# A change to a kernel

A Trainium2 kernel in raw Bass. Each change is traced through the code before it is run; then its result is given, and at the end why.

## The inputs

From the reference program:

~~~python
D_MODEL = 2048
BATCH = 1
SEQ = 256
DEPTH = 1
GRID_W = 64
N_META = 16
EPS = 1e-6
NEG_INF = -1e30
NA_HEADS = 8
NA_HEAD_DIM = 128
NA_WIN_ROWS = 8
NA_WIN_COLS = 16
NA_COL_BLOCK = 16
NA_KEY_COLS = NA_COL_BLOCK + NA_WIN_COLS
MLA_HEADS = 8
MLA_Q_RANK = 512
MLA_KV_RANK = 256
MLA_NOPE_DIM = 128
MLA_ROPE_DIM = 64
MLA_V_DIM = 128
MLA_QK_DIM = MLA_NOPE_DIM + MLA_ROPE_DIM
ROPE_THETA = 10000.0
Q_BLOCK = 128
D_FF = 5632
CONV_W = 3
NA_WIDTH = NA_HEADS * NA_HEAD_DIM
MLA_WIDTH = MLA_HEADS * MLA_V_DIM
D_MIX = NA_WIDTH + MLA_WIDTH
IN_COLS = 3 * NA_WIDTH + MLA_Q_RANK + MLA_KV_RANK + MLA_ROPE_DIM
IN_SPLITS = [NA_WIDTH, 2 * NA_WIDTH, 3 * NA_WIDTH, 3 * NA_WIDTH + MLA_Q_RANK, 3 * NA_WIDTH + MLA_Q_RANK + MLA_KV_RANK]
HEAD_DIM = 128
MOBA_HEADS = 8
MOBA_BLOCK = 256
MOBA_TOPK = 3
MOBA_Q_CHUNK = 32
SB_HEADS = 8
SB_Q_BLOCK = 128
POOL_WINDOWS = (2, 4, 8, 16)
POOL_GROUPS = len(POOL_WINDOWS)
POOL_GROUP = 256
POOL_WIDTH = POOL_GROUP * POOL_GROUPS
N_BRANCH = 3
def setup_inputs(seed=0):
    out = dict(first_inputs(seed))
    for name, value in second_inputs(seed + 1).items():
        if name != "x":
            out[name + "_2"] = value
    return out
def setup_inputs(seed=0):
    import zlib
    import numpy as np
    out = dict(_drawn_inputs(seed))
    spreads = {}
    factors = {'conv_b': 8.0,
     'norm_mix_2': 6.208,
     'norm_ffn_2': 17.829,
     'pool_scale_2': 8.0,
     'norm_final_2': 7.919,
     'rel_bias_2': 4.884}
    for name, (base, spread) in spreads.items():
        noise = np.random.default_rng([zlib.crc32(name.encode()), seed]).standard_normal(out[name].shape)
        drawn = base * np.exp(spread * noise) if base else spread * noise
        out[name] = __import__('jax').numpy.asarray(drawn.astype(out[name].dtype))
    for name, factor in factors.items():
        out[name] = (out[name] * factor).astype(out[name].dtype)
    return out
~~~

## The kernel

This version passes the check below. Parts that the changes do not touch are left out, as marked.

~~~python
from contextlib import ExitStack
import numpy as np
import concourse.bass as bass
from concourse import mybir
F32 = mybir.dt.float32
F32R = mybir.dt.float32r
ACT = mybir.ActivationFunctionType
ALU = mybir.AluOpType
AX_X = mybir.AxisListType.X
P = 128
D = 2048
DB = D // P
META = 16
SEQ = 256
L = META + SEQ
Q0 = META - 2
NQ = L - Q0
QT = 3
QR = NQ // QT
KR = -(-L // 3)
KR2 = L - 2 * KR
LN_EXP = "natural_log_exp_and_others"
HEADS = 8
EPS = 1e-6
NEG = -1e30
FF = 5632
FFB = FF // P
GRID = 64
ROWS = SEQ // GRID
RPR, RPW = 15, 2 * GRID - 1
ROPE = 64
CQB, CKVB = 4, 2
MLA_QK = 192
WINDOWS = (2, 4, 8, 16)
DISTS = 2 * SEQ - 1
COPIES = 32
BUCKETS = 32
GC = 512
CE = 1024
RING = 4
WARM = 7
AHEAD = 2
CD = DB // 2
CF = FFB // 2
CH = HEADS // 2
VEC_SIZES = dict(mix_g=DB, ffn_g=DB, conv_w=3 * FFB, conv_b=FFB, cq_g=CQB, ckv_g=CKVB, na_q_g=1,
                 na_k_g=1, q_nope_g=1, q_rope_g=1, k_nope_g=1, k_rope_g=1, out_g=DB, mix2_g=DB,
                 ffn2_g=DB, final_g=DB, pool_scale=HEADS)
VEC = {name: sum(list(VEC_SIZES.values())[:i]) for i, name in enumerate(VEC_SIZES)}
NVEC = sum(VEC_SIZES.values())
class At:
    def __init__(self, n=0, g=0):
        self.n, self.g = n, g
    def past(self, chunks, groups):
        return At(self.n + chunks, self.g + groups)
class Turn:
    def __init__(self, at, i, chunks, groups):
        assert chunks % RING == 0
        self.first, self.i, self.chunks, self.groups = at, i, chunks, groups
def chunks_behind(at, j=0):
    return at.n + j if isinstance(at, At) else at.i * at.chunks + (at.first.n + j)
def groups_behind(at, per, j=0):
    return at.g * per + j if isinstance(at, At) else at.i * (at.groups * per) + (at.first.g * per + j)
def shifted(at, chunks, groups):
    if isinstance(at, At):
        return at.past(chunks, groups)
    return Turn(at.first.past(chunks, groups), at.i, at.chunks, at.groups)
def slot_of(at, j):
    return (at.n + j if isinstance(at, At) else at.first.n + j) % RING
def loads_of_slot(at, j):
    if isinstance(at, At):
        return (at.n + j) // RING + 1
    return at.i * (at.chunks // RING) + ((at.first.n + j) // RING + 1)
def build(nc, hT, wts, vecs, ident, ones, tril, triu, cos_sin, rp, meta_b, na_mask, relT, onehot,
          neg, inv_count, out):
    NCH = wts.shape[0]
    dist_dram = nc.dram_tensor("distances", (COPIES, HEADS, DISTS + 1), F32, kind="Internal").ap()
    with ExitStack() as ctx:
        def sb(name, shape, dt=F32):
            return ctx.enter_context(nc.sbuf_tensor(name, shape, dt))
        def sem(name):
            return ctx.enter_context(nc.semaphore(name))
# ... lines 83 to 100 left out
        BIG = 90496
        arena = (nc.sbuf_usable_end - BIG) // 32 * 32
        assert nc.sbuf_base <= arena
        def at(name, offset, shape, dt=F32):
            return nc.alloc_sbuf_tensor_at(name, shape, dt, offset=arena + offset)
# ... lines 106 to 114 left out
        mixbh = at("mixbh", 65280, [P, HEADS, L], F32R)
        mixbl = at("mixbl", 47872, [P, HEADS, L], F32R)
# ... lines 117 to 129 left out
        oq = at("oq", T0, [P, 4, NQ])
# ... lines 131 to 158 left out
        SBN = 3 * P
# ... lines 160 to 174 left out
        acc = ctx.enter_context(nc.psum_tensor("acc", [P, 4, 512], F32))
        aux = ctx.enter_context(nc.psum_tensor("aux", [P, 4, 512], F32))
# ... lines 177 to 181 left out
        block_done = sem("block_done")
        bank_free = sem("bank_free")
# ... lines 184 to 201 left out
        STEPS = ("sqn", "sq", "sqa", "vc", "sums", "rs", "qk", "vtp", "vt", "scores", "sx", "exp", "p", "pt", "ptc", "ptd", "pv", "out", "done")
        S = {k: {s: sem(f"{k}_{s}") for s in STEPS} for k in ("na", "mla", "moba")}
        SB = {s: sem(f"sb_{s}") for s in ("copy", "z", "v", "zs", "ln", "sp", "cum", "u", "exp", "a", "pv", "out", "done")}
        class Att:
            def __init__(self, kind, rows, tiles, keys, key_rows, scale, sx, pt, vt, osq, small, ss):
                self.sx, self.pt, self.vt, self.osq, self.small, self.ss = sx, pt, vt, osq, small, ss
                self.kind, self.rows, self.tiles, self.keys, self.scale = kind, rows, tiles, keys, scale
                self.nq = rows * tiles
                self.kt = [(k // key_rows, k, min(key_rows, keys - k)) for k in range(0, keys, key_rows)]
                self.s = S[kind]
        NA = Att("na", QR, QT, L, KR, float(P) ** -0.5, sx_na, pt_na, vt_na, osq_na, small_na, ss_na)
        MLA = Att("mla", QR, QT, L, KR, float(MLA_QK) ** -0.5, sx, pt, vt, osq, small, ss)
        MOBA = Att("moba", P, SEQ // P, SEQ, P, float(P) ** -0.5, sx, pt, vt, osq, small, ss)
        AT_CQ = At()
        AT_CKV = AT_CQ.past(CD, 1)
        AT_QUP = AT_CKV.past(CD, 1)
        AT_KVUP = AT_QUP.past(6, 3)
        AT_QKV = AT_KVUP.past(4, 4)
        AT_OUTB = AT_QKV.past(6 * CD, 6)
        AT_OUTA = AT_OUTB.past(4 * CH, 4)
        AT_FFN = AT_OUTA.past(4 * CH, 4)
        AT_DOWN = AT_FFN.past(11 * 2 * CD, 22)
        AT_IN2 = AT_DOWN.past(4 * CF, 4)
        AT_IN2S = AT_IN2.past(6 * CD, 6)
        AT_MERGEA = AT_IN2S.past(8 * CD, 8)
        AT_POOL = AT_MERGEA.past(4 * (CD + CH), 8)
        AT_MERGE = AT_POOL.past(2, 2)
# ... lines 229 to 231 left out
        AT_END = AT_DOWN2.past(4 * CF, 4)
        assert nc.sbuf_base <= arena
        assert AT_END.n + RING == NCH
        NCONST = 3 * 16
        NA_DMAS = 7
        MOBA_LOADS = 2 * (P // COPIES) * 16
        def flat(ap):
            return ap.rearrange("p e n -> p (e n)")
# ... lines 240 to 242 left out
            def load(n, slot):
                sp.dma_start(raw[:, slot, :], wts[bass.ds(n, 1)].rearrange("c p f -> p (c f)"))\
                    .then_inc(raw_landed[slot], 16)
            sp.dma_start(vec[:], vecs).then_inc(vec_landed, 16)
            def load_h(q):
                sp.dma_start(h[:, 4 * q:4 * q + 4, :], hT[:, 4 * q:4 * q + 4, :]).then_inc(h_landed[q], 16)
# ... lines 249 to 269 left out
        def _(pool):
# ... lines 271 to 282 left out
            with pool.Fori(0, HEADS) as i:
# ... lines 284 to 296 left out
                pool.wait_ge(bias_landed, i * (16 * NA_DMAS) + 16 * NA_DMAS)
                pool.tensor_tensor(bias[0:QR], bias[0:QR], mask_s[0:QR], ALU.add).then_inc(bias_masked, 1)
            pool.wait_ge(dist_stored, 16)
            pool.wait_ge(chunk_used, AT_IN2.n + 1)
# ... lines 301 to 312 left out
            def then(ins):
                steps[0] += 1
                ins.then_inc(pool_step, 1)
                pool.wait_ge(pool_step, steps[0])
# ... lines 317 to 333 left out
        def _(act):
            def high_part(at, j):
                j += AHEAD
                act.wait_ge(raw_landed[slot_of(at, j)], loads_of_slot(at, j) * 16)
                if not (isinstance(at, At) and at.n + j < RING):
                    act.wait_ge(chunk_used, chunks_behind(at, j - RING + 1))
                act.activation(whi[:, slot_of(at, j), :], raw[:, slot_of(at, j), :], ACT.Copy).then_inc(hi_ready, 1)
            def high_parts(at, count, first=0):
                for j in range(first, count):
                    high_part(at, j)
            def inv_rms(dst, src, n_features, wait, wait_n, done):
                act.wait_ge(wait, wait_n)
                act.activation(dst, src, ACT.Ln, scale=1.0 / n_features, bias=eps_s[:, 0:1])
                act.drain()
                act.activation(dst, dst, ACT.Exp, scale=-0.5).then_inc(done, 1)
            def residual(at, b0, gain, cols, dst_cols, chunks, first=0, ahead=False):
                high_parts(at, chunks, first)
                if ahead:
                    high_part(shifted(at, chunks, 1), 0)
                for ob in range(4):
                    act.wait_ge(bank_free, groups_behind(at, 4, 4 + ob + 1))
                    if gain is not None:
                        act.activation(xh[:, bass.ds(b0 + ob, 1), dst_cols], h[:, bass.ds(b0 + ob, 1), cols],
                                       ACT.Copy, scale=vec[:, bass.ds(b0 + (VEC[gain] + ob), 1)])\
                            .then_inc(xh_ready, 1)
                n = cols.stop - cols.start
                act.activation(quad_b[:, :, 0:n], h[:, bass.ds(b0, 4), cols], ACT.Square).then_inc(sq_ready, 1)
            def exponentials(a, hd):
                act.wait_ge(a.s["sx"], hd + 1)
                src, scale = (aux, a.scale) if a is MLA else (a.sx, 1.0)
                for t in range(a.tiles):
                    last = act.activation(a.sx[0:a.rows, t, 0:a.keys], src[0:a.rows, t, 0:a.keys], ACT.Exp,
                                          bias=a.small[0:a.rows, 0, t:t + 1], scale=scale,
                                          accum_out=a.small[0:a.rows, 1, t:t + 1])
                last.then_inc(a.s["exp"], 1)
            def copy_transposed(a, hd):
                act.wait_ge(a.s["pt"], hd + 1)
                r = a.kt[0][2]
                act.activation(a.pt[0:r, 0:2, 0:a.nq], aux[0:r, 0:2, 0:a.nq], ACT.Copy).then_inc(a.s["ptc"], 1)
            def copy_values_transposed(a):
                act.activation(flat(a.vt[0:KR, 0:2, :]), aux[0:KR, 3, 0:2 * P], ACT.Copy)
                act.activation(a.vt[0:KR2, 2, :], aux[0:KR2, 3, 2 * P:3 * P], ACT.Copy).then_inc(a.s["vt"], 1)
            def outputs(a, hd, dst, gain):
                act.wait_ge(a.s["pv"], hd + 1)
                act.activation(flat(dst[:, bass.ds(hd, 1), 0:NQ]), aux[:, 3, 0:NQ], ACT.Copy,
                               scale=vec[:, bass.ds(hd + gain, 1)])
                act.activation(a.osq[:], aux[:, 3, 0:NQ], ACT.Square).then_inc(a.s["out"], 1)
            def mla_squares(hd):
                act.activation(sq2[:, 0, :], flat(qnope[:, bass.ds(hd, 1), :]), ACT.Square)
                act.activation(sq2[:, 1, :], flat(knope[:, bass.ds(hd, 1), :]), ACT.Square).then_inc(MLA.s["sqn"], 1)
                act.activation(vc[:], flat(vmla[:, bass.ds(hd, 1), :]), ACT.Copy)
            def mla_rope_squares(hd):
                act.activation(sqr[:], flat(qrope[:, bass.ds(hd, 1), :]), ACT.Square)
                act.activation(qg[:], flat(qrope[:, bass.ds(hd, 1), :]), ACT.Copy,
                               scale=vec[0:ROPE, VEC["q_rope_g"]:VEC["q_rope_g"] + 1]).then_inc(MLA.s["sq"], 1)
            def na_squares(hd):
                act.wait_ge(bank_free, 4 + 4 * (AT_QKV.g + 3 * (hd // 4) + 2))
                act.activation(sq2_na[:], qkv[:, 0:2 * HEADS, :].rearrange("p (s e) n -> p s e n", e=HEADS)
                               [:, :, hd, :], ACT.Square).then_inc(NA.s["sq"], 1)
            def na_values(hd):
                act.wait_ge(bank_free, 4 + 4 * (AT_QKV.g + 3 * (hd // 4) + 3))
                act.activation(vc_na[:], qkv[:, 2 * HEADS + hd, :], ACT.Copy).then_inc(NA.s["vc"], 1)
# ... lines 396 to 413 left out
            def latent(at, k0, blocks, gain, c0):
                act.wait_ge(bank_free, groups_behind(at, 4, 4 + 4))
                for k in range(blocks):
                    act.activation(lath[:, k0 + k, c0:L], quad_a[:, k, c0:L], ACT.Copy,
                                   scale=vec[:, gain + k:gain + k + 1])
                return act.activation(quad_b[:, 0:blocks, c0:L], quad_a[:, 0:blocks, c0:L], ACT.Square)
            high_parts(AT_CKV, 2)
            latent(AT_CQ, 0, CQB, VEC["cq_g"], Q0).then_inc(lat_hi, 1)
            high_parts(AT_CKV, 4, 2)
            inv_rms(rs_a[:, Q0:L], aux[:, 3, Q0:L], CQB * P, lat_sum, 1, lat_rs)
# ... lines 424 to 500 left out
            def norm_in_first_group(at, k, done=0):
                high_parts(at, CD - 1, done)
                inv_rms(rstd[:], aux[:, 3, 0:L], D, ss_sum, k, rs_ready)
                high_part(at, CD - 1)
            def ffn(start, turn0, k, before_silu):
                def turn(at, i, first):
                    norm_in_first_group(at, k, 1) if first else high_parts(at, CD)
                    high_parts(shifted(at, CD, 1), before_silu)
                    act.wait_ge(silu_in, i + (turn0 + 1))
                    act.activation(quad_b[:, :, 0:SEQ], quad_b[:, :, 0:SEQ], ACT.Silu).then_inc(silu_out, 1)
                    high_parts(shifted(at, CD, 1), CD, before_silu)
                    act.wait_ge(bank_free, groups_behind(at, 4, 4 + 8))
                    act.activation(acth[:, bass.ds(i * 4, 4), :], quad_a[:, :, 0:SEQ], ACT.Copy).then_inc(act_hi, 1)
                turn(start, 0, True)
                with act.Fori(1, 11) as i:
                    turn(Turn(start, i, 2 * CD, 2), i, False)
# ... lines 517 to 543 left out
            def gate(at):
                act.wait_ge(bank_free, groups_behind(at, 4, 4 + 4))
                act.activation(quad_a[:, :, 0:SEQ], quad_a[:, :, 0:SEQ], ACT.Sigmoid).then_inc(gate_out, 1)
# ... lines 547 to 601 left out
            def times_final_g(b):
                act.activation(h[:, b, META:L], h[:, b, META:L], ACT.Copy,
                               scale=vec[:, VEC["final_g"] + b:VEC["final_g"] + b + 1]).then_inc(hg_ready, 1)
# ... lines 605 to 619 left out
        def _(dve):
            def low_part(at, j):
                j += AHEAD
                dve.wait_ge(hi_ready, chunks_behind(at, j + 1))
                dve.tensor_tensor(wlo[:, slot_of(at, j), :], raw[:, slot_of(at, j), :],
                                  whi[:, slot_of(at, j), :].bitcast(F32), ALU.subtract).then_inc(lo_ready, 1)
            def low_parts(at, count, first=0):
                for j in range(first, count):
                    low_part(at, j)
            def wait_block(at, chunks, ob):
                if ob < 3:
                    dve.wait_ge(block_done, groups_behind(at, 3, ob + 1))
                else:
                    dve.wait_ge(chunk_used, chunks_behind(at, chunks))
            def times_rms(at, chunks, dst, cols, scale=None, rows=P):
                scale = rstd if scale is None else scale
                n = cols.stop - cols.start
                for ob in range(4):
                    wait_block(at, chunks, ob)
                    dve.tensor_tensor(dst(ob), acc[0:rows, ob, 0:n], scale[0:rows, cols], ALU.mult)\
                        .then_inc(bank_free, 1)
            def add_squares(n):
                for ob in range(4):
                    if ob:
                        dve.drain()
                    last = dve.tensor_tensor(ss[:, L - n:L], ss[:, L - n:L], quad_b[:, ob, 0:n], ALU.add)
                return last
            def residual(at, b0, chunks, gain, cols, dst_cols, xh0, sq0, scale=None, first=0, ahead=False):
                low_parts(at, chunks, first)
                n = cols.stop - cols.start
                for ob in range(4):
# ... lines 651 to 656 left out
                    hb = flat(h[:, bass.ds(b0 + ob, 1), cols])
                    dve.tensor_tensor(hb, src, hb, ALU.add).then_inc(bank_free, 1)
                if ahead:
                    low_part(shifted(at, chunks, 1), 0)
# ... lines 661 to 672 left out
            def scaled_scores(a, hd, bias=None, bias_ready=None):
                R, T, K = a.rows, a.tiles, a.keys
                dve.wait_ge(a.s["scores"], hd + 1)
                if bias is None:
                    dve.tensor_reduce(a.small[0:R, 3, 0:T], aux[0:R, 0:T, 0:K], AX_X, ALU.max, negate=True)
                    dve.drain()
                    dve.tensor_scalar(a.small[0:R, 0, 0:T], a.small[0:R, 3, 0:T], a.scale, None, ALU.mult)\
                        .then_inc(a.s["sx"], 1)
                    return
                dve.wait_ge(*bias_ready)
                dve.scalar_tensor_tensor(a.sx[0:R, 0:T, 0:K], aux[0:R, 0:T, 0:K], a.scale, bias[0:R, 0:T, 0:K],
                                         ALU.mult, ALU.add).then_inc(bias_free, 1)
                dve.drain()
                dve.tensor_reduce(a.small[0:R, 0, 0:T], a.sx[0:R, 0:T, 0:K], AX_X, ALU.max, negate=True)\
                    .then_inc(a.s["sx"], 1)
            def probabilities(a, hd):
                R, T, K = a.rows, a.tiles, a.keys
                dve.wait_ge(a.s["exp"], hd + 1)
                dve.reciprocal(a.small[0:R, 2, 0:T], a.small[0:R, 1, 0:T])
                dve.drain()
                for t in range(T):
                    last = dve.tensor_scalar(a.sx[0:R, t, 0:K], a.sx[0:R, t, 0:K], a.small[0:R, 2, t:t + 1], None,
                                             ALU.mult)
                last.then_inc(a.s["p"], 1)
            def copy_transposed(a, hd):
                dve.wait_ge(a.s["pt"], hd + 1)
                dve.tensor_copy(a.pt[0:KR2, 2, 0:a.nq], aux[0:KR2, 2, 0:a.nq]).then_inc(a.s["ptd"], 1)
            def outputs(a, hd, hi, lo, gain):
                dve.wait_ge(a.s["out"], hd + 1)
                dve.scalar_tensor_tensor(flat(lo[:, bass.ds(hd, 1), 0:NQ]), aux[:, 3, 0:NQ], vec[:, bass.ds(hd + gain, 1)],
                                         flat(hi[:, bass.ds(hd, 1), 0:NQ]).bitcast(F32), ALU.mult, ALU.subtract)
                dve.tensor_tensor(a.ss[:, Q0:L], a.ss[:, Q0:L], a.osq[:], ALU.add).then_inc(a.s["done"], 1)
            def rotated(dst, src):
                dve.drain()
                dve.tensor_tensor(dst[0:ROPE // 2], src[ROPE // 2:ROPE], sin_s[ROPE // 2:ROPE], ALU.mult)
                dve.tensor_tensor(dst[ROPE // 2:ROPE], src[0:ROPE // 2], sin_s[0:ROPE // 2], ALU.mult)
                dve.drain()
                dve.tensor_tensor(src, src, cos_s, ALU.mult)
                dve.drain()
                dve.tensor_tensor(dst, dst, src, ALU.add)
            def add_key_rope_squares(hd):
                dve.wait_ge(MLA.s["sqn"], hd + 1)
                dve.tensor_tensor(sq2[0:ROPE, 1, :], sq2[0:ROPE, 1, :], kpe_sq, ALU.add)
            def add_query_rope_squares(hd):
                dve.wait_ge(MLA.s["sq"], hd + 1)
                dve.tensor_tensor(sq2[0:ROPE, 0, :], sq2[0:ROPE, 0, :], sqr[:], ALU.add).then_inc(MLA.s["sqa"], 1)
            def mla_normed(hd):
                dve.wait_ge(MLA.s["rs"], hd + 1)
                dve.scalar_tensor_tensor(qn[:, 0:NQ], flat(qnope[:, bass.ds(hd, 1), Q0:L]),
                                         vec[:, VEC["q_nope_g"]:VEC["q_nope_g"] + 1], sq2[:, 0, Q0:L],
                                         ALU.mult, ALU.mult)
                dve.scalar_tensor_tensor(kn[:], flat(knope[:, bass.ds(hd, 1), :]),
                                         vec[:, VEC["k_nope_g"]:VEC["k_nope_g"] + 1], sq2[:, 1, :],
                                         ALU.mult, ALU.mult)
                dve.tensor_tensor(kr[:], kpe, sq2[0:ROPE, 1, :], ALU.mult)
                dve.drain()
                dve.tensor_tensor(qr[:, 0:NQ], sqr[:, Q0:L], sq2[0:ROPE, 0, Q0:L], ALU.mult)\
                    .then_inc(MLA.s["qk"], 1)
            def na_normed(hd):
                dve.wait_ge(NA.s["rs"], hd + 1)
                dve.scalar_tensor_tensor(qn_na[:, 0:NQ], qkv[:, hd, Q0:L],
                                         vec[:, VEC["na_q_g"]:VEC["na_q_g"] + 1], sq2_na[:, 0, Q0:L], ALU.mult, ALU.mult)
                dve.scalar_tensor_tensor(kn_na[:], qkv[:, HEADS + hd, :],
                                         vec[:, VEC["na_k_g"]:VEC["na_k_g"] + 1], sq2_na[:, 1, :], ALU.mult, ALU.mult)\
                    .then_inc(NA.s["qk"], 1)
            dve.memset(vc[:], 0.0).then_inc(warm_ready, 1)
            dve.memset(eps_s[:], EPS)
            dve.memset(ss[:], 0.0)
            for q in (qnope[:, :, 0:Q0], qrope[:, :, 0:Q0], qkv[:, 0:HEADS, 0:Q0]):
                dve.memset(q, 0.0)
            dve.drain()
            dve.sem_inc(bank_free, 4)
            dve.sem_inc(eps_ready, 1)
# ... lines 746 to 765 left out
            dve.wait_ge(rs_ready, 1)
            times_rms(AT_CQ, CD, lambda ob: quad_a[:, ob, Q0:L], slice(Q0, L))
            dve.memset(ss[:], 0.0)
            low_parts(AT_CKV, 2)
            dve.wait_ge(lat_hi, 1)
            for k in range(CQB):
                last = dve.scalar_tensor_tensor(latl[:, k, Q0:L], quad_a[:, k, Q0:L],
                                                vec[:, VEC["cq_g"] + k:VEC["cq_g"] + k + 1],
                                                lath[:, k, Q0:L].bitcast(F32), ALU.mult, ALU.subtract)
            last.then_inc(lat_ready, 1)
            low_parts(AT_CKV, CD, 2)
# ... lines 777 to 787 left out
            for g in range(3):
# ... lines 789 to 792 left out
                if g < 2:
                    times_rms(at, 2, lambda ob: qnope[:, 4 * g + ob, Q0:L], slice(Q0, L), rs_a)
                    continue
                for ob in range(4):
                    wait_block(at, 2, ob)
                    dve.tensor_tensor(qrope[:, 2 * ob, Q0:L], acc[0:ROPE, ob, 0:NQ], rs_a[0:ROPE, Q0:L], ALU.mult)
                    dve.tensor_tensor(qrope[:, 2 * ob + 1, Q0:L], acc[ROPE:P, ob, 0:NQ], rs_a[ROPE:P, Q0:L], ALU.mult)\
                        .then_inc(bank_free, 1)
            dve.wait_ge(consts_landed, NCONST)
# ... lines 802 to 808 left out
            dve.wait_ge(dist_sum, 1)
            dve.tensor_tensor(dist, aux[0:HEADS, 0, 0:DISTS + 1], neg_s[:], ALU.add).then_inc(dist_ready, 1)
            dve.memset(ss_na[:], 0.0)
            for j in range(6 * CD):
                hd, step = j // 6, j % 6
                na = hd - 4
                def evict_group():
                    if j % CD == CD - 1:
                        half, part = divmod(j // CD, 3)
                        c0 = 0 if part else Q0
                        times_rms(AT_QKV.past(j - CD + 1, j // CD), CD,
                                  lambda ob: qkv[:, part * HEADS + 4 * half + ob, c0:L], slice(c0, L))
                if step == 0:
                    add_key_rope_squares(hd)
                    if hd:
                        outputs(MLA, hd - 1, mixbh, mixbl, VEC["out_g"] + HEADS)
                    add_query_rope_squares(hd)
                    low_part(AT_QKV, j)
                    if na >= 0:
                        na_normed(na)
                elif step == 1:
                    rotated(sqr[:], qg[:])
                    low_part(AT_QKV, j)
                    evict_group()
                    mla_normed(hd)
                elif step == 2:
                    if na == 0:
                        dve.wait_ge(dist_stored, 16)
                    if na >= 0:
                        scaled_scores(NA, na, bias, (bias_masked, na + 1))
                    low_part(AT_QKV, j)
                elif step == 3:
                    if na >= 0:
                        probabilities(NA, na)
                    scaled_scores(MLA, hd)
                    low_part(AT_QKV, j)
                    evict_group()
                elif step == 4:
                    if na >= 0:
                        copy_transposed(NA, na)
                    probabilities(MLA, hd)
                    low_part(AT_QKV, j)
                else:
                    copy_transposed(MLA, hd)
                    if na >= 0:
                        outputs(NA, na, mixah, mixal, VEC["out_g"])
                    low_part(AT_QKV, j)
                    evict_group()
            for hd in range(4, HEADS):
                at = AT_OUTB.past((hd - 4) * CH, hd - 4)
                if hd == 4:
                    outputs(MLA, HEADS - 1, mixbh, mixbl, VEC["out_g"] + HEADS)
                    dve.drain()
                    dve.sem_inc(ss_ready, 1)
                else:
                    outputs(NA, hd - 1, mixah, mixal, VEC["out_g"])
                na_normed(hd)
                low_part(at, 0)
                scaled_scores(NA, hd, bias, (bias_masked, hd + 1))
                low_part(at, 1)
                probabilities(NA, hd)
                low_part(at, 2)
                copy_transposed(NA, hd)
                low_part(at, 3)
                if hd == 4:
                    dve.wait_ge(rs_ready, 2)
                    dve.memset(ss[:], 0.0)
                for ob in range(4):
                    wait_block(at, CH, ob)
                    dve.tensor_tensor(oq[:, ob, :], acc[:, ob, 0:NQ], rs_b[:, 0:NQ], ALU.mult).then_inc(bank_free, 1)
                dve.drain()
                hq = h[:, 4 * (hd - 4):4 * (hd - 3), Q0:L]
                dve.tensor_tensor(hq, hq, oq[:], ALU.add)
            outputs(NA, HEADS - 1, mixah, mixal, VEC["out_g"])
            dve.drain()
            dve.sem_inc(ss_ready, 1)
            low_parts(AT_OUTA, 2)
            dve.wait_ge(rs_ready, 3)
            residual(AT_OUTA, 0, CH, "ffn_g", slice(Q0, L), slice(Q0, L), lambda b: DB + b, 5, rs_a, 2, True)
            with dve.Fori(1, 4) as i:
                residual(Turn(AT_OUTA, i, CH, 1), i * 4, CH, "ffn_g", slice(Q0, L), slice(Q0, L),
                         lambda b: i * 4 + (DB + b), i + 5, rs_a, 1, True)
            dve.memset(quad_a[:, :, NQ:NQ + 1], 0.0)
            def ffn(start, turn0, k, conv):
                c0 = Q0 if conv else META
                nt = L - c0
                def turn(at, i, done=0):
                    low_parts(at, CD, done)
                    dve.wait_ge(rs_ready, k)
                    times_rms(at, CD, lambda ob: (quad_a if conv else quad_b)[:, ob, 0:nt], slice(c0, L))
                    dve.drain()
                    if conv:
                        for tap in range(3):
                            low_part(shifted(at, CD, 1), tap)
                            if tap:
                                dve.drain()
                            for ob in range(4):
                                w = vec[:, bass.ds(i * 4 + (VEC["conv_w"] + tap * FFB + ob), 1)]
                                src = quad_a[:, ob, 1 + tap:1 + tap + SEQ]
                                if tap == 0:
                                    last = dve.tensor_scalar(quad_b[:, ob, 0:SEQ], src, w,
                                                             vec[:, bass.ds(i * 4 + (VEC["conv_b"] + ob), 1)],
                                                             ALU.mult, ALU.add)
                                else:
                                    last = dve.scalar_tensor_tensor(quad_b[:, ob, 0:SEQ], src, w, quad_b[:, ob, 0:SEQ],
                                                                    ALU.mult, ALU.add)
                        last.then_inc(silu_in, 1)
                    else:
                        dve.sem_inc(silu_in, 1)
                    at = shifted(at, CD, 1)
                    low_parts(at, CD, 3 if conv else 0)
                    dve.wait_ge(silu_out, i + (turn0 + 1))
                    dve.tensor_tensor(quad_b[:, :, 0:SEQ], quad_b[:, :, 0:SEQ],
                                      rstd[:, META:L].unsqueeze(1).to_broadcast([P, 4, SEQ]), ALU.mult)
                    dve.drain()
                    for ob in range(4):
                        wait_block(at, CD, ob)
                        dve.tensor_tensor(quad_a[:, ob, 0:SEQ], acc[:, ob, 0:SEQ], quad_b[:, ob, 0:SEQ], ALU.mult)\
                            .then_inc(bank_free, 1)
                    dve.wait_ge(act_hi, i + (turn0 + 1))
# ... lines 929 to 947 left out
            with dve.Fori(0, HEADS) as i:
                at = Turn(AT_IN2S, i, CD, 1)
                for j in range(CD):
                    low_part(at, j)
                    if j == 0:
                        scaled_scores(MOBA, i, bias2, (bias_landed, i * MOBA_LOADS + (16 * NA_DMAS * HEADS + MOBA_LOADS)))
                    elif j == 2:
                        probabilities(MOBA, i)
                    elif j == 5:
                        dve.wait_ge(MOBA.s["out"], i + 1)
                        dve.tensor_tensor(flat(yal[:, bass.ds(i, 1), :]), aux[:, 3, 0:SEQ],
# ... lines 959 to 961 left out
            def gates(at):
                times_rms(at, CD, lambda ob: quad_a[:, ob, 0:SEQ], slice(META, L))
            def branch(at, i, gate_n, dst):
                dve.wait_ge(gate_out, gate_n)
                for ob in range(4):
                    wait_block(at, CH, ob)
                    dve.tensor_tensor(dst(ob), acc[:, ob, 0:SEQ], quad_a[:, ob, 0:SEQ], ALU.mult).then_inc(bank_free, 1)
            dve.wait_ge(tables_landed, 48)
            with dve.Fori(0, 4) as i:
                start = Turn(AT_MERGEA, i, CD + CH, 2)
                for j in range(CD + CH):
# ... lines 973 to 978 left out
                    if step == 0:
                        dve.wait_ge(SB["z"], hd + 1)
                        dve.tensor_scalar(sbz[:], aux[:, 0, 0:SBN], float(P) ** -0.5, None, ALU.mult).then_inc(SB["zs"], 1)
                    elif step == 1:
                        dve.wait_ge(SB["ln"], hd + 1)
                        dve.scalar_tensor_tensor(sbs[:], sbz[:], 0.0, sbl[:], ALU.max, ALU.add)
                        dve.drain()
                        for c in (0, 2 * P):
                            last = dve.tensor_tensor(sbs[:, c:c + P], sbs[:, c:c + P], triu_s[:], ALU.mult)
                        last.then_inc(SB["sp"], 1)
                        dve.scalar_tensor_tensor(sbz[:], sbz[:], 0.0, sbl[:], ALU.min, ALU.subtract)
                        dve.drain()
                    elif step == 3:
                        dve.wait_ge(SB["cum"], hd + 1)
                        dve.tensor_tensor(sbz[:], sbz[:], aux[:, 2, 0:SBN], ALU.subtract).then_inc(SB["u"], 1)
                    elif step == 4:
                        dve.wait_ge(SB["exp"], hd + 1)
                        for c in (0, 2 * P):
                            last = dve.tensor_tensor(sbl[:, c:c + P], sbl[:, c:c + P], triu_s[:], ALU.mult)
                        last.then_inc(SB["a"], 1)
                    elif step == 5:
                        dve.wait_ge(SB["out"], hd + 1)
                        dve.tensor_tensor(flat(ycl[:, bass.ds(hd, 1), :]), aux[:, 3, 0:SEQ],
# ... lines 1002 to 1011 left out
            with dve.Fori(0, 4) as i:
                for b in range(2):
# ... lines 1014 to 1018 left out
                    branch(at, i, i * 2 + (5 + b), lambda ob: quad_b[:, ob, 0:SEQ])
                    dve.drain()
                    mq4 = msum[:, bass.ds(i * 4, 4), :]
                    last = dve.tensor_tensor(mq4, mq4, quad_b[:, :, 0:SEQ], ALU.add)
                last.then_inc(m_sum, 1)
                low_part(shifted(at, CH, 1), 0)
# ... lines 1025 to 1027 left out
            with dve.Fori(0, 4) as i:
                residual(Turn(AT_OUT2, i, CD, 1), i * 4, CD, "ffn2_g", slice(META, L), slice(0, SEQ),
                         lambda b: i * 4 + (3 * DB + b), i + 13, None, 1, True)
            ffn(AT_FFN2, 11, 6, False)
            for k in range(4):
                residual(AT_DOWN2.past(k * CF, k), 4 * k, CF, None, slice(META, L), None, None, 17 + k if k < 3 else None)
            dve.wait_ge(rs_ready, 7)
            for q in range(4):
                dve.wait_ge(hg_ready, 4 * q + 4)
                hq = h[:, 4 * q:4 * q + 4, META:L]
                dve.tensor_tensor(hq, hq, rstd[:, META:L].unsqueeze(1).to_broadcast([P, 4, SEQ]), ALU.mult)\
                    .then_inc(out_ready, 1)
        @block.tensor
        def _(pe):
            def chunk(at, j, chunks, x_hi, x_lo, n, blocks=4, width=P, row=GC, per_chunk=2, halfway=None):
                slot = slot_of(at, j)
                pe.wait_ge(lo_ready, chunks_behind(at, j + 1))
                for ob in range(blocks):
                    if halfway and ob == 2:
                        halfway()
                    if j == 0:
                        pe.wait_ge(bank_free, groups_behind(at, 4, ob + 1))
                    w = ROPE if blocks < 4 and ob == blocks - 1 else width
                    dst = acc[0:w, ob, 0:n]
                    for t in range(per_chunk):
                        c = t * row + ob * width
                        hi, lo = whi[:, slot, c:c + w], wlo[:, slot, c:c + w]
                        kt = j * per_chunk + t
                        pe.matmul(dst, hi, x_hi(kt), start=kt == 0, stop=False)
                        pe.matmul(dst, hi, x_lo(kt), start=False, stop=False)
                        last = pe.matmul(dst, lo, x_hi(kt), start=False, stop=kt == chunks * per_chunk - 1)
                    if j == chunks - 1 and ob < blocks - 1:
                        last.then_inc(block_done, 1 if ob < blocks - 2 else 5 - blocks)
                last.then_inc(chunk_used, 1)
            def group(at, chunks, *args, waits={}, **kwargs):
                for j in range(chunks):
                    if j in waits:
                        pe.wait_ge(*waits[j])
                    chunk(at, j, chunks, *args, **kwargs)
            def token_sums(wait, n_wait, of=ss):
                pe.wait_ge(wait, n_wait)
                pe.matmul(aux[:, 3, 0:L], ones_s[:], of[:], start=True, stop=True).then_inc(ss_sum, 1)
            def norm_in_first_group(at, x_hi, x_lo, n, x0):
                for j in range(CD):
                    if j % 2 == 0:
                        pe.wait_ge(x_ready, x0 + j // 2 + 1)
                    chunk(at, j, CD, x_hi, x_lo, n)
                    if j == CD - 3:
                        token_sums(x_ready, x0 + 4)
            def transpose_probabilities(a, hd):
                pe.wait_ge(a.s["p"], hd + 1)
                for t in range(a.tiles):
                    for kt, k, nk in a.kt:
                        last = pe.transpose(aux[0:nk, kt, t * a.rows:(t + 1) * a.rows], a.sx[0:a.rows, t, k:k + nk],
                                            ident_s[0:a.rows, 0:a.rows])
                last.then_inc(a.s["pt"], 1)
            def weigh_values(a, hd):
                pe.wait_ge(a.s["ptc"], hd + 1)
                if len(a.kt) > 2:
                    pe.wait_ge(a.s["ptd"], hd + 1)
                for kt, k, nk in a.kt:
                    last = pe.matmul(aux[:, 3, 0:a.nq], a.vt[0:nk, kt, :], a.pt[0:nk, kt, 0:a.nq], start=kt == 0,
                                     stop=kt == len(a.kt) - 1)
                last.then_inc(a.s["pv"], 1)
            def transpose_values(src, tiles):
                for kt, k, nk in tiles:
                    last = pe.transpose(aux[0:nk, 3, kt * P:kt * P + P], src[:, k:k + nk], ident_s[:])
                return last
            def x1(t):
                return lambda kt: t[:, kt, :]
            def x2(t):
                return lambda kt: t[:, kt, 0:SEQ]
            def xq(t):
                return lambda kt: t[:, kt, 0:NQ]
            def xtail(t):
                return lambda kt: t[:, kt, Q0:L]
            def first_chunk(x_hi, x_lo, n):
                pe.wait_ge(hi_ready, 1)
# ... lines 1106 to 1120 left out
            for j in range(CD):
# ... lines 1122 to 1124 left out
                else:
                    chunk(AT_CQ, j, CD, xtail(xh), xtail(xl), NQ)
                if j == CD - 2:
                    pe.wait_ge(consts_landed, NCONST)
                    token_sums(sq_used, 4)
            for j in range(CD):
                chunk(AT_CKV, j, CD, x1(xh), x1(xl), L, blocks=3)
                if j == 3:
                    pe.wait_ge(lat_hi, 1)
                    pe.wait_ge(rs_ready, 1)
                    for k in range(CQB):
                        last = pe.matmul(aux[:, 3, Q0:L], ones_s[:], quad_b[:, k, Q0:L], start=k == 0, stop=k == CQB - 1)
                    last.then_inc(lat_sum, 1)
            pe.wait_ge(lat_ready, 1)
# ... lines 1139 to 1151 left out
            def mla_sums(hd):
                pe.wait_ge(MLA.s["sqa"], hd + 1)
                pe.wait_ge(MLA.s["done"], hd + 1)
                for k in range(2):
                    pe.matmul(aux[:, k, 0:L], ones_s[:], sq2[:, k, :], start=True, stop=True)
                transpose_values(vc, MLA.kt).then_inc(MLA.s["sums"], 1)
            def mla_scores(hd):
                pe.wait_ge(MLA.s["qk"], hd + 1)
                for t in range(QT):
                    pe.matmul(aux[0:QR, t, 0:L], qn[:, t * QR:(t + 1) * QR], kn[:], start=True, stop=False)
                for t in range(QT):
                    last = pe.matmul(aux[0:QR, t, 0:L], qr[:, t * QR:(t + 1) * QR], kr[:], start=False, stop=True)
                last.then_inc(MLA.s["scores"], 1)
            def na_sums(hd):
                pe.wait_ge(NA.s["sq"], hd + 1)
                for s in range(2):
                    last = pe.matmul(aux[:, s, 0:L], ones_s[:], sq2_na[:, s, :], start=True, stop=True)
                last.then_inc(NA.s["sums"], 1)
            def na_scores(hd):
                pe.wait_ge(NA.s["qk"], hd + 1)
                for t in range(QT):
                    last = pe.matmul(aux[0:QR, t, 0:L], qn_na[:, t * QR:(t + 1) * QR], kn_na[:], start=True, stop=True)
                last.then_inc(NA.s["scores"], 1)
            def na_values(hd):
                pe.wait_ge(NA.s["vc"], hd + 1)
                pe.wait_ge(NA.s["done"], hd + 1)
                transpose_values(vc_na, NA.kt).then_inc(NA.s["vtp"], 1)
            for j in range(6 * CD):
                if j // CD % 3 == 0:
                    chunk(AT_QKV.past(j // CD * CD, j // CD), j % CD, CD, xtail(xh), xtail(xl), NQ)
                else:
                    chunk(AT_QKV.past(j // CD * CD, j // CD), j % CD, CD, x1(xh), x1(xl), L)
                hd, step = j // 6, j % 6
                na = hd - 4
                if step == 0:
                    if na >= 0:
                        pe.wait_ge(NA.s["rs"], na + 1)
                    mla_sums(hd)
                elif step == 1 and na >= 0:
                    pe.wait_ge(MLA.s["rs"], hd + 1)
                    na_scores(na)
                    pe.wait_ge(MLA.s["vt"], hd + 1)
                    na_values(na)
                elif step == 2:
                    if na >= 0:
                        pe.wait_ge(NA.s["sx"], na + 1)
                    mla_scores(hd)
                elif step == 3 and na >= 0:
                    pe.wait_ge(MLA.s["exp"], hd + 1)
                    transpose_probabilities(NA, na)
                elif step == 4:
                    if na >= 0:
                        weigh_values(NA, na)
                    transpose_probabilities(MLA, hd)
                elif step == 5:
                    if na >= 0:
                        pe.wait_ge(NA.s["done"], na + 2)
                    weigh_values(MLA, hd)
                    if na >= -1:
                        na_sums(na + 1)
            for hd in range(4, HEADS):
                at = AT_OUTB.past((hd - 4) * CH, hd - 4)
                def finish_head():
                    weigh_values(NA, hd)
                    if hd + 1 < HEADS:
                        na_sums(hd + 1)
                for j in range(CH):
                    chunk(at, j, CH, xq(mixbh), xq(mixbl), NQ, halfway=finish_head if j == 3 else None)
                    if j == 0:
                        na_scores(hd)
                        pe.wait_ge(MLA.s["done"], HEADS + 1)
                    elif j == 1 and hd == 4:
                        token_sums(ss_ready, 1)
                    elif j == 2:
                        pe.wait_ge(rs_ready, 2)
                        na_values(hd)
                        transpose_probabilities(NA, hd)
            for j in range(CH):
                pe.wait_ge(NA.s["done"], 2 * j + 3)
                if j == 2:
                    token_sums(ss_ready, 2, ss_na)
                chunk(AT_OUTA, j, CH, xq(mixah), xq(mixal), NQ)
            with pe.Fori(1, 4) as i:
                group(Turn(AT_OUTA, i, CH, 1), CH, xq(mixah), xq(mixal), NQ)
            def ffn(start, c0, c1, n, x0):
                def turn(at, first):
                    xs = (lambda kt: xh[:, kt, c0:c0 + n], lambda kt: xl[:, kt, c0:c0 + n], n)
                    norm_in_first_group(at, *xs, x0) if first else group(at, CD, *xs)
                    group(shifted(at, CD, 1), CD, lambda kt: xh[:, kt, c1:c1 + SEQ], lambda kt: xl[:, kt, c1:c1 + SEQ],
                          SEQ)
                turn(start, True)
                with pe.Fori(1, 11) as i:
                    turn(Turn(start, i, 2 * CD, 2), False)
            def down(start, a0):
                for k in range(4):
                    group(start.past(k * CF, k), CF, x1(acth), x1(actl), SEQ,
                          waits={0: (act_ready, a0 + 10), CF - 2: (act_ready, a0 + 11)} if k == 0 else {})
            ffn(AT_FFN, Q0, META, NQ, 8)
            down(AT_DOWN, 0)
            norm_in_first_group(AT_IN2, x2(xh), x2(xl), SEQ, 12)
            with pe.Fori(1, 6) as i:
                group(Turn(AT_IN2, i, CD, 1), CD, x2(xh), x2(xl), SEQ)
            with pe.Fori(0, HEADS) as i:
                at = Turn(AT_IN2S, i, CD, 1)
                for j in range(CD):
                    chunk(at, j, CD, x2(xh), x2(xl), SEQ)
                    if j == 0:
                        pe.wait_ge(MOBA.s["qk"], i + 1)
                        pe.wait_ge(MOBA.s["done"], i + 1)
                        for t in range(2):
                            pe.matmul(aux[:, t, 0:SEQ], mq[:, 0, t * P:(t + 1) * P], mq[:, 1, :], start=True, stop=True)
                        transpose_values(mq[:, 2, :], MOBA.kt).then_inc(MOBA.s["scores"], 1)
                    elif j == 3:
                        transpose_probabilities(MOBA, i)
                    elif j == 5:
                        weigh_values(MOBA, i)
            pe.wait_ge(tables_landed, 48)
            pe.wait_ge(MOBA.s["done"], HEADS + 1)
            with pe.Fori(0, 4) as i:
                start = Turn(AT_MERGEA, i, CD + CH, 2)
                for j in range(CD + CH):
                    if j < CD:
                        chunk(start, j, CD, x2(xh), x2(xl), SEQ)
                    else:
                        chunk(shifted(start, CD, 1), j - CD, CH, x1(yah), x1(yal), SEQ)
                    hd, step = i * 2 + j // 6, j % 6
                    if step == 0:
# ... lines 1279 to 1285 left out
                        last.then_inc(SB["z"], 1)
                    elif step == 3:
                        pe.wait_ge(SB["sp"], hd + 1)
                        pe.matmul(aux[:, 2, 0:SEQ], tril_s[:], sbs[:, 0:SEQ], start=True, stop=False)
                        pe.matmul(aux[:, 2, P:SEQ], ones_s[:], sbs[:, SEQ:SBN], start=False, stop=True)
                        pe.matmul(aux[:, 2, SEQ:SBN], tril_s[:], sbs[:, SEQ:SBN], start=True, stop=True)\
                            .then_inc(SB["cum"], 1)
                    elif step == 5:
                        pe.wait_ge(SB["a"], hd + 1)
                        pe.wait_ge(SB["v"], hd + 1)
# ... lines 1296 to 1331 left out
def _blocks(a, n):
    return np.ascontiguousarray(np.asarray(a).reshape(n, P).T)
def _chunks(w, c0, c1, rows=2, width=GC):
    part = w[:, c0:c1]
    if c1 - c0 < width:
        part = np.concatenate([part, np.zeros((w.shape[0], width - (c1 - c0)), w.dtype)], axis=1)
    n = w.shape[0] // (rows * P)
    return part.reshape(n, rows, P, width).transpose(0, 2, 1, 3).reshape(n, P, rows * width)
def _layout(inputs):
# ... lines 1341 to 1343 left out
    stream = []
    def groups(w, lo=0, hi=None):
        for c in range(lo, w.shape[1] if hi is None else hi, GC):
            stream.append(_chunks(w, c, c + GC))
    w_in = one["w_in"]
# ... lines 1349 to 1387 left out
    def column(a, n=P):
        c = np.zeros((P, 1), np.float32)
        c[:n, 0] = a
        return c
# ... lines 1392 to 1411 left out
def _constants():
# ... lines 1413 to 1422 left out
    mask[2:, META:] = np.where(np.tile(seen, (ROWS, ROWS)), 0.0, NEG)
# ... lines 1424 to 1438 left out
_ARGS = ("hT", "wts", "vecs", "ident", "ones", "tril", "triu", "cos_sin", "rp", "meta_b", "na_mask", "relT",
         "onehot", "neg", "inv_count")
def kernel(**inputs):
# ... lines 1442 to 1446 left out
    for name in _ARGS:
        a = np.ascontiguousarray(given[name])
        arrays[f"in_{name}"] = a
        args.append(nc.dram_tensor(f"in_{name}", a.shape, F32, kind="ExternalInput").ap())
    out = nc.dram_tensor("out_T", (P, DB, SEQ), F32, kind="ExternalOutput").ap()
# ... lines 1452 to 1456 left out
~~~

## The check

Each version is built for the chip and then run in the instruction-level simulator with its race detector on. The run must end, and the outputs must be finite and agree with the reference within bounds. A version can fail by a data race, a semaphore race, a deadlock, NaN or inf, wrong values, a read of memory that it has not written, or a refusal by the build. The simulator fills memory that was never written with NaN and refuses most reads of bytes that still belong to an earlier tile. The race detector takes semaphore waits and drains, with what follows from them, as order. Queue order serves between TensorE's matmuls and transposes, except in the row-tile case below; on another engine it does not order a compute instruction's write after an earlier compute instruction's read, whatever the distance. It also counts as data races, when nothing orders them, two engines on one PSUM bank and 32-partition quadrant, reads included; two matmuls from different row tiles of one tiling mode into one bank and quadrant; and two Pool instructions in which different Q7 cores both read or both write the same 16 partitions, the cores being counted from each operand's start partition. A wait on an engine's compute instruction covers its earlier compute instructions. Most reads of SBUF or PSUM bytes last written under another tensor's name are refused, padding included.

## Change 1, to the kernel above

~~~diff
--- before.py
+++ after.py
@@ -854,15 +854,20 @@
                         outputs(NA, na, mixah, mixal, VEC["out_g"])
                     low_part(AT_QKV, j)
                     evict_group()
+            def add_to_h(hd):
+                dve.drain()
+                hq = h[:, 4 * (hd - 4):4 * (hd - 3), Q0:L]
+                dve.tensor_tensor(hq, hq, oq[:], ALU.add)
             for hd in range(4, HEADS):
                 at = AT_OUTB.past((hd - 4) * CH, hd - 4)
                 if hd == 4:
                     outputs(MLA, HEADS - 1, mixbh, mixbl, VEC["out_g"] + HEADS)
                     dve.drain()
                     dve.sem_inc(ss_ready, 1)
-                else:
+                na_normed(hd)
+                if hd > 4:
                     outputs(NA, hd - 1, mixah, mixal, VEC["out_g"])
-                na_normed(hd)
+                    add_to_h(hd - 1)
                 low_part(at, 0)
                 scaled_scores(NA, hd, bias, (bias_masked, hd + 1))
                 low_part(at, 1)
@@ -876,10 +881,8 @@
                 for ob in range(4):
                     wait_block(at, CH, ob)
                     dve.tensor_tensor(oq[:, ob, :], acc[:, ob, 0:NQ], rs_b[:, 0:NQ], ALU.mult).then_inc(bank_free, 1)
-                dve.drain()
-                hq = h[:, 4 * (hd - 4):4 * (hd - 3), Q0:L]
-                dve.tensor_tensor(hq, hq, oq[:], ALU.add)
             outputs(NA, HEADS - 1, mixah, mixal, VEC["out_g"])
+            add_to_h(HEADS - 1)
             dve.drain()
             dve.sem_inc(ss_ready, 1)
             low_parts(AT_OUTA, 2)
@@ -1216,7 +1219,7 @@
                     if hd + 1 < HEADS:
                         na_sums(hd + 1)
                 for j in range(CH):
-                    chunk(at, j, CH, xq(mixbh), xq(mixbl), NQ, halfway=finish_head if j == 3 else None)
+                    chunk(at, j, CH, xq(mixbh), xq(mixbl), NQ)
                     if j == 0:
                         na_scores(hd)
                         pe.wait_ge(MLA.s["done"], HEADS + 1)
@@ -1226,6 +1229,8 @@
                         pe.wait_ge(rs_ready, 2)
                         na_values(hd)
                         transpose_probabilities(NA, hd)
+                    elif j == 3:
+                        finish_head()
             for j in range(CH):
                 pe.wait_ge(NA.s["done"], 2 * j + 3)
                 if j == 2:
~~~

### Trace

1. Hunks in order.
 - A new helper `add_to_h(hd)` holds a drain, then `hq += oq`, with h blocks 4(hd-4) to 4(hd-3)-1.
 - In the DVE loop over heads 4..7, `na_normed(hd)` now precedes `outputs(NA, hd-1)`, which is followed by `add_to_h(hd-1)`. This touches qn_na, kn_na, mixal, ss_na, oq, h, aux bank 3 and semaphores NA rs/qk/out/done.
 - The loop's tail loses its drain and add. After the loop come `outputs(NA, 7)`, `add_to_h(7)`, a drain and `sem_inc(ss_ready, 1)`.
 - On PE, `finish_head` moves from before block 2 of chunk 3 to after chunk 3. It touches aux banks 0, 1, 3 and NA pv/sums.

2. Head 4. `outputs(MLA, 7)`, drain, `ss_ready`, then `na_normed(4)`: the old order. No add runs, because `hd > 4` is false, so oq is not read before its first write. `na_sums(4)` comes from QKV step 5 with hd=7, na+1=4. Nothing changes here.

3. Head 5: can `na_normed(5)` wait for ever on NA rs >= 6? It needs `na_sums(5)`, issued by `finish_head` of head 4. That needs PE through chunk 3, whose low part comes from `low_part(at, 1)` (AHEAD=2), then ptc and ptd >= 5. ptd comes from `copy_transposed(NA, 4)`, earlier on DVE. `na_sums` waits only on NA sq. No printed wait on this path needs NA done >= 6. The ACT loop for these heads is left out; a wait there on NA done before rs is not visible.

4. Could DVE stall in head 4's evictions? `wait_block` needs three block_done increments (blocks 0, 1, 2: 1+1+1) and then chunk_used. All come from chunk 3, now before `finish_head`, so they arrive no later in PE order. The next group's chunk 0 waits for bank_free 4g+ob+1, supplied by the oq multiplies with the initial 4. Its low part was made by the prior `low_part(at, 2)`. PE then waits on qk(6), given by `na_normed(5)`, which precedes `outputs(4)`. No cycle.

5. Does aux bank 3 stay held until DVE has read pv(4)? PE's next write to it is `na_values(5)`, which waits done >= 6. Done starts one ahead (the wait `hd + 1` at head 0), and `outputs(NA, 4)` makes it 6. It runs before scaled_scores(5). `na_scores(5)` touches banks 0..2 only, while outputs reads bank 3. For ACT against DVE, outputs waits on NA out. Ordered.

6. `finish_head` placement: `na_sums(hd+1)` writes banks 0 and 1 after ptc, and DVE's bank 2 read is covered by ptd. weigh_values opens its group with `start=kt == 0` in aux 3, apart from acc's open groups; now acc's group is closed anyway. ACT's vt copy read bank 3 earlier; its place before ptc is in unseen lines, but the wait itself is unchanged.

7. qn_na and kn_na are rewritten by `na_normed(5)` before outputs(4). Their reader `na_scores(4)` precedes `na_sums(5)` on PE, and rs(5) follows from those sums. Outputs does not read them.

8. oq read after write: `add_to_h` opens with `dve.drain()`. Write after read: `add_to_h(4)` reads oq, and head 5 rewrites it. DVE queue order would not suffice, but `scaled_scores` and `probabilities` each drain in between. That closes it for heads 5, 6 and 7.

9. oq's lifetime now spans `na_normed(hd)`. Does oq, at T0 with 4×258×4 = 4128 bytes, overlap qn_na or kn_na? Those addresses are left out. NA heads 0..3 run interleaved with MLA temporaries, hence the separate `_na` buffers; T0 being the MLA area would make them disjoint, but that is not printed. osq_na, sq2_na and vc_na were already writable by ACT around oq's old life.

10. osq_na: ACT rewrites it for head 5 after pv(5), which follows PE's done >= 6, so DVE has read head 4's values. ss_na additions of successive heads have drains between.

11. Tail: `outputs(7)` makes done 9, which meets `2 * j + 3` at j=3. ss_ready 2 comes after `add_to_h(7)` and a drain, so `token_sums(ss_ready, 2, ss_na)` sees the full sum. Each h block group 0..3 is added once (heads 4..7). `residual(AT_OUTA, ...)` updates h after that drain, and ACT reads h behind bank_free of OUTA. OUTA chunks 0 and 1 have low parts from head 7; chunk 2's follows the tail without needing PE.

12. Operands are the same legal SBUF forms as before. The riskiest access is the delayed oq read; the drain in `add_to_h` and those in `scaled_scores` close its ordering, leaving only the unseen placement and the unseen ACT order. The forecast is a pass.

Verdict before the run: it passes the check (chance of passing: 86 in 100).

### Result

The version passed the check. It also gave the right result on a Trainium2 chip.

## Why change 1 passed

A near version failed with a data race:

~~~text
RaceCondition: Single-core race (core 0)
READ(oq_72) without proper synchronization with prior op WRITE(oq_72) which is DVE instruction #401, but this READ is only synchronized with DVE instructions through #398.
Prior Instruction I-3878 : DVE TensorTensor wait:S[block_done]>=46 out=[dt.float32@oq_72_set:[[1032, 128], [1, 258]]] in=[dt.float32@acc_set:[[2048, 128], [1, 258]], dt.float32@rs_b_set:[[272, 128], [1, 258]]] op=AluOpType.mult  update:S[bank_free]++1
Current Instruction I-3891 : DVE TensorTensor out=[dt.float32@h_set+14:[[4352, 128], [272, 4], [1, 258]]] in=[dt.float32@h_set+14:[[4352, 128], [272, 4], [1, 258]], dt.float32@oq_72_set:[[1032, 128], [1, 1032]]] op=AluOpType.add 
~~~

From that version to this one:

~~~diff
--- before.py
+++ after.py
@@ -856,4 +856,5 @@
                     evict_group()
             def add_to_h(hd):
+                dve.drain()
                 hq = h[:, 4 * (hd - 4):4 * (hd - 3), Q0:L]
                 dve.tensor_tensor(hq, hq, oq[:], ALU.add)
~~~

The easiest place to break is the delayed read of `oq`. Before the change, the four multiplies into `oq` were followed at once by `dve.drain()` and the add. Now the add for head 4 runs in head 5, after `na_normed(5)` and `outputs(NA, 4)`. The first line of `add_to_h`, `dve.drain()`, keeps it ordered after the multiplies.

The near version lacked only that line. Its message pairs I-3878 with I-3891. The write waits for `block_done` >= 46, which is 15 * 3 + 1: head 4, block 0. The read is the add into `h` at offset 14, head 4's blocks. The reader was synchronized only through DVE #398, while the write is #401. Counting back over the memset and `low_part(at, 3)`, #398 is likely `copy_transposed(NA, 4)`, whose `ptd` leads through PE to the `rs` wait of `na_normed(5)`. The waits passed on the way therefore do not cover the multiplies.

The rule is in the check and the message: queue order on DVE does not make this read safe. The Trainium skill's VectorE page likewise says that the pipeline flush does not make a same-engine read-after-write safe. The reverse hazard, the next head's multiplies over the read `oq`, is closed by the drains in `scaled_scores` and `probabilities`. This version also gave the right result on a chip; the near version on a chip is not run.

The trace in hindsight. The forecast was right. Step 8 decided it: it named the opening `dve.drain()` for the read and the later drains for the rewrite of `oq`.

One phrase in step 11 is false: chunk 2's low part follows the tail "without needing PE". The tail's `outputs(NA, HEADS - 1, ...)` waits for NA `out` >= 8, which follows PE's `pv` from `weigh_values(NA, 7)`. There is still no cycle, because PE issues `finish_head()` of head 7 before the OUTA chunks.

Steps 3, 6 and 9 leaned on left-out lines: the ACT loop, the order of the values copy, and the addresses of `T0`, `qn_na` and `kn_na`; step 9's disjointness was a guess. The pass settles all three for the simulator.

To carry over. When a same-engine read is moved later past other instructions and waits, check that a drain or a wait between the last write and the read covers that write itself; here the waits reached only #398 while the write was #401. Then check the next rewrite of the buffer against the delayed read.
